# Earlier start of the low-part split for turned queries in the attention phase: opening order, ScalarE copies, VectorE waits

A Trainium2 kernel in raw Bass, reviewed for correctness before it was run.

## The reference

~~~python
import jax, jax.numpy as jnp
from jax import lax
import numpy as np
D_MODEL = 1024
BATCH = 1
SEQ = 2048
DEPTH = 1
ATT_HEADS = 8
ATT_KV_HEADS = 2
HEAD_DIM = 64
ATT_WIDTH = ATT_HEADS * HEAD_DIM
KV_WIDTH = ATT_KV_HEADS * HEAD_DIM
IDX_HEADS = 8
IDX_DIM = 64
TOPK_MAX = 256
Q_BLOCK = 128
ROPE_THETA = 500000.0
ROPE_FRACTION = 4
HG_HEADS = 4
HG_KDIM = 128
HG_VDIM = 128
HG_FWIDTH = HG_HEADS * HG_KDIM
HG_WIDTH = HG_HEADS * HG_VDIM
CHUNK = 64
MIX_WIDTH = ATT_WIDTH + HG_WIDTH
D_FF = ((-(-8 * D_MODEL // 3) + 255) // 256) * 256
NORM_EPS = 1e-6
IN_SPLITS = (ATT_WIDTH, KV_WIDTH, KV_WIDTH, IDX_HEADS * IDX_DIM, IDX_DIM, IDX_HEADS,
             HG_FWIDTH, HG_FWIDTH, HG_WIDTH, HG_WIDTH)
IN_WIDTH = sum(IN_SPLITS)
kernel_name = "hymba_dsa_hgrn2_sandwich_layer"
def rms_norm(x, gain):
    x32 = x.astype(jnp.float32)
    y = x32 * lax.rsqrt(jnp.mean(x32 * x32, axis=-1, keepdims=True) + NORM_EPS)
    return (y * gain.astype(jnp.float32)).astype(x.dtype)
def partial_rope(x, pos):
    d = x.shape[-1]
    rd = d // ROPE_FRACTION
    half = rd // 2
    inv = ROPE_THETA ** (-jnp.arange(half, dtype=jnp.float32) / half)
    ang = pos.astype(jnp.float32)[:, None] * inv[None, :]
    ang = ang.reshape((ang.shape[0],) + (1,) * (x.ndim - 3) + (half,))
    cos = jnp.cos(ang).astype(x.dtype)
    sin = jnp.sin(ang).astype(x.dtype)
    x1 = x[..., :half]
    x2 = x[..., half:rd]
    return jnp.concatenate([x1 * cos - x2 * sin, x2 * cos + x1 * sin, x[..., rd:]], axis=-1)
def split_columns(p):
    pts = []
    acc = 0
    for s in IN_SPLITS[:-1]:
        acc += s
        pts.append(acc)
    return jnp.split(p, pts, axis=-1)
def dsa_attention(q, k, v, qi, ki, wi):
    B, T = q.shape[0], q.shape[1]
    S = k.shape[1]
    topk = min(TOPK_MAX, S // 4)
    nb = T // Q_BLOCK
    key_pos = jnp.arange(S)
    group = ATT_HEADS // ATT_KV_HEADS
    def to_blocks(a):
        return jnp.swapaxes(a.reshape((B, nb, Q_BLOCK) + a.shape[2:]), 0, 1)
    qpos = jnp.arange(T).reshape(nb, Q_BLOCK)
    def block(args):
        qb, qib, wib, tpos = args
        rel = jax.nn.relu(jnp.einsum('bthd,bsd->btsh', qib, ki))
        iscore = jnp.einsum('btsh,bth->bts', rel, wib).astype(jnp.float32)
        causal = key_pos[None, :] <= tpos[:, None]
        iscore = jnp.where(causal[None], iscore, -jnp.inf)
        _, idx = lax.top_k(iscore, topk)
        valid = idx <= tpos[None, :, None]
        ksel = jax.vmap(lambda kk, ii: kk[ii])(k, idx)
        vsel = jax.vmap(lambda vv, ii: vv[ii])(v, idx)
        qg = qb.reshape(B, Q_BLOCK, ATT_KV_HEADS, group, HEAD_DIM)
        s = jnp.einsum('btgrd,btkgd->btgrk', qg, ksel).astype(jnp.float32) * (HEAD_DIM ** -0.5)
        s = jnp.where(valid[:, :, None, None, :], s, -jnp.inf)
        p = jax.nn.softmax(s, axis=-1).astype(v.dtype)
        o = jnp.einsum('btgrk,btkgd->btgrd', p, vsel)
        return o.reshape(B, Q_BLOCK, ATT_WIDTH)
    out = lax.map(block, (to_blocks(q), to_blocks(qi), to_blocks(wi), qpos))
    return jnp.swapaxes(out, 0, 1).reshape(B, T, ATT_WIDTH)
def hgrn2_chunkwise(q, k, v, logf):
    B, T, H, K = q.shape
    V = v.shape[-1]
    nc = T // CHUNK
    def chunks(a):
        return jnp.moveaxis(a.reshape(B, nc, CHUNK, H, a.shape[-1]), 1, 0)
    tri = jnp.tril(jnp.ones((CHUNK, CHUNK), dtype=bool))
    def step(state, inp):
        qc, kc, vc, gc = inp
        b = jnp.cumsum(gc, axis=1)
        o_inter = jnp.einsum('bthk,bhkv->bthv', qc * jnp.exp(b), state)
        diff = b[:, :, None] - b[:, None, :]
        decay = jnp.exp(jnp.where(tri[None, :, :, None, None], diff, -jnp.inf))
        a = jnp.einsum('bthk,bshk,btshk->bhts', qc, kc, decay)
        o_intra = jnp.einsum('bhts,bshv->bthv', a, vc)
        b_last = b[:, -1]
        new_state = jnp.exp(b_last)[..., None] * state + jnp.einsum(
            'bshk,bshv->bhkv', kc * jnp.exp(b_last[:, None] - b), vc)
        return new_state, o_inter + o_intra
    s0 = jnp.zeros((B, H, K, V), jnp.float32)
    _, o = lax.scan(step, s0, (chunks(q), chunks(k), chunks(v), chunks(logf)))
    return jnp.moveaxis(o, 0, 1).reshape(B, T, H, V)
def hgrn2_mixer(hq, hf, hi, hg, lb_param, out_gain, layer):
    B, T = hq.shape[0], hq.shape[1]
    lb = jnp.cumsum(jax.nn.softmax(lb_param.astype(jnp.float32), axis=0), axis=0)[layer]
    f = lb + (1.0 - lb) * jax.nn.sigmoid(hf.astype(jnp.float32))
    logf = jnp.log(f).reshape(B, T, HG_HEADS, HG_KDIM)
    k = (1.0 - f).reshape(B, T, HG_HEADS, HG_KDIM)
    q = jax.nn.silu(hq.astype(jnp.float32)).reshape(B, T, HG_HEADS, HG_KDIM)
    v = hi.astype(jnp.float32).reshape(B, T, HG_HEADS, HG_VDIM)
    o = hgrn2_chunkwise(q, k, v, logf)
    o = rms_norm(o, out_gain.reshape(HG_HEADS, HG_VDIM))
    o = o.reshape(B, T, HG_WIDTH) * jax.nn.silu(hg.astype(jnp.float32))
    return o.astype(hq.dtype)
def setup_inputs(seed: int = 0) -> dict:
    key = jax.random.key(seed)
    ks = jax.random.split(key, 13)
    f32 = jnp.float32
    def w(k, shape, fan_in):
        return jax.random.normal(k, shape, f32) * (fan_in ** -0.5)
    def gain(k, shape):
        return 1.0 + 0.02 * jax.random.normal(k, shape, f32)
    return {
        "x": jax.random.normal(ks[0], (BATCH, SEQ, D_MODEL), f32),
        "norm_pre_mix": gain(ks[1], (DEPTH, D_MODEL)),
        "w_in": w(ks[2], (DEPTH, D_MODEL, IN_WIDTH), D_MODEL),
        "w_out": w(ks[3], (DEPTH, MIX_WIDTH, D_MODEL), MIX_WIDTH),
        "norm_post_mix": gain(ks[4], (DEPTH, D_MODEL)),
        "hg_lower_bound": jax.random.normal(ks[5], (DEPTH + 1, HG_FWIDTH), f32),
        "hg_out_norm": gain(ks[6], (DEPTH, HG_WIDTH)),
        "norm_pre_ffn": gain(ks[7], (DEPTH, D_MODEL)),
        "w_gate": w(ks[8], (DEPTH, D_MODEL, D_FF), D_MODEL),
        "w_up": w(ks[9], (DEPTH, D_MODEL, D_FF), D_MODEL),
        "w_down": w(ks[10], (DEPTH, D_FF, D_MODEL), D_FF),
        "norm_post_ffn": gain(ks[11], (DEPTH, D_MODEL)),
    }
def reference(x, norm_pre_mix, w_in, w_out, norm_post_mix, hg_lower_bound, hg_out_norm,
              norm_pre_ffn, w_gate, w_up, w_down, norm_post_ffn):
    B, T, _ = x.shape
    pos = jnp.arange(T)
    idx_scale = (IDX_HEADS ** -0.5) * (IDX_DIM ** -0.5)
    for l in range(DEPTH):
        h = rms_norm(x, norm_pre_mix[l])
        proj = jnp.einsum('btd,de->bte', h, w_in[l])
        q, k, v, qi, ki, wi, hq, hf, hi, hg = split_columns(proj)
        q = partial_rope(q.reshape(B, T, ATT_HEADS, HEAD_DIM), pos)
        k = partial_rope(k.reshape(B, T, ATT_KV_HEADS, HEAD_DIM), pos)
        v = v.reshape(B, T, ATT_KV_HEADS, HEAD_DIM)
        qi = partial_rope(qi.reshape(B, T, IDX_HEADS, IDX_DIM), pos)
        ki = partial_rope(ki, pos)
        wi = wi * idx_scale
        att_out = dsa_attention(q, k, v, qi, ki, wi)
        hg_out = hgrn2_mixer(hq, hf, hi, hg, hg_lower_bound, hg_out_norm[l], l)
        mix = jnp.einsum('bte,ed->btd', jnp.concatenate([att_out, hg_out], axis=-1), w_out[l])
        x = x + rms_norm(mix, norm_post_mix[l])
        h2 = rms_norm(x, norm_pre_ffn[l])
        ff = jax.nn.silu(jnp.einsum('btd,df->btf', h2, w_gate[l])) * jnp.einsum('btd,df->btf', h2, w_up[l])
        ff = jnp.einsum('btf,fd->btd', ff, w_down[l])
        x = x + rms_norm(ff, norm_post_ffn[l])
    return x
_drawn_inputs = setup_inputs
def setup_inputs(seed=0):
    import zlib
    import numpy as np
    out = dict(_drawn_inputs(seed))
    spreads = {}
    factors = {'norm_post_mix': 3.496,
     'hg_out_norm': 3.459,
     'norm_pre_ffn': 3.443,
     'norm_post_ffn': 4.894}
    for name, (base, spread) in spreads.items():
        noise = np.random.default_rng([zlib.crc32(name.encode()), seed]).standard_normal(out[name].shape)
        drawn = base * np.exp(spread * noise) if base else spread * noise
        out[name] = __import__('jax').numpy.asarray(drawn.astype(out[name].dtype))
    for name, factor in factors.items():
        out[name] = (out[name] * factor).astype(out[name].dtype)
    return out
~~~

## The kernel before

This version passed the check below.

Parts that the change does not touch are left out, as marked.

~~~python
from contextlib import ExitStack
import numpy as np
import concourse.bass as bass
from concourse import mybir
F32 = mybir.dt.float32
F32R = mybir.dt.float32r
BF16 = mybir.dt.bfloat16
ALU = mybir.AluOpType
ACT = mybir.ActivationFunctionType
AX_X = mybir.AxisListType.X
P = 128
T, D = 2048, 1024
NB = T // P
KD = D // P
HEADS, KV, HD = 8, 2, 64
GROUP = HEADS // KV
ATT = HEADS * HD
IH = 8
TOPK = 256
HG, HK = 4, 128
FF = 2816
NF = FF // P
EPS = 1e-6
ROPE = 8
THETA = 500000.0
SPLITS = (512, 128, 128, 512, 64, 8, 512, 512, 512, 512)
Q0, K0, V0, QI0, KI0, WI0, HQ0, HF0, HI0, HG0 = [sum(SPLITS[:n]) for n in range(10)]
IN_W = sum(SPLITS)
CHUNKS = [(HQ0 + 342 * n, 342) for n in range(5)] + [(HQ0 + 1710, 338)] + [(338 * n, 338) for n in range(4)]
NC_IN = len(CHUNKS)
NH_IN = 6
CW = 342
W_AT = [KD * sum(w for _, w in CHUNKS[:n]) for n in range(NC_IN)]
IDX_SCALE = (IH ** -0.5) * (HD ** -0.5)
SM_SCALE = HD ** -0.5
NEG = -1.0e30
TAKEN = -3.0e38
LEVELS = (64, 32, 16, 8, 4, 2, 1)
NM = len(LEVELS) + 1
NL = len(LEVELS)
SB = 512
NS = T // SB
TS = SB // P
# ... lines 44 to 62 left out
class Carried:
    def __init__(self, nc, ctx):
        def sb(name, shape):
            return ctx.enter_context(nc.sbuf_tensor(name, shape, F32))
# ... lines 67 to 73 left out
        self.const_in = ctx.enter_context(nc.semaphore("c_const_in"))
        self.row_in = [ctx.enter_context(nc.semaphore(f"c_row_in{n}")) for n in range(2)]
# ... lines 76 to 88 left out
def project_hgrn_phase(nc, a, proj_d, mix_d, kept):
    HG_COLS, AT_COLS = list(range(NH_IN)), list(range(NH_IN, NC_IN))
    PASSES = [(0, HG_COLS), (0, AT_COLS), (1, HG_COLS), (2, HG_COLS), (2, AT_COLS), (3, HG_COLS),
              (3, AT_COLS), (1, AT_COLS)]
    chunks = [(s, col) for s, cols in PASSES for col in cols]
    NPROD = 4 * len(chunks)
# ... lines 95 to 98 left out
    SLOTS = 9
# ... lines 100 to 113 left out
    NT = len(tiles)
    with ExitStack() as ctx:
        def sb(name, shape, dt=F32):
            return ctx.enter_context(nc.sbuf_tensor(name, shape, dt))
        def psum(name, shape):
            return ctx.enter_context(nc.psum_tensor(name, shape, F32))
        def sem(name):
            return ctx.enter_context(nc.semaphore("p_" + name))
# ... lines 122 to 166 left out
        SA = psum("SA_p", [P, 2, 1024])
        PJ = psum("PJ", [P, 3, 512])
        SD = psum("SD", [P, 512])
# ... lines 170 to 200 left out
        for b in range(NB):
            ends = [begin[b]] + [slot_end(b, k) for k in range(SLOTS)]
            for k, what in enumerate((("hqk", "tail"), ("decay0",), ("decay1",), ("level0",), ("decay2",),
# ... lines 204 to 206 left out
                enter_turns(ends[k], ends[k + 1])
        def pair(key):
            return SA[:, use[key] % 2, :]
        def wait_pair_read(eng, n):
# ... lines 211 to 217 left out
        def linker(eng, step):
# ... lines 219 to 223 left out
            return link
        def heads(ap, n=HG):
            return ap.rearrange("p (h t) -> p h t", h=n)
        def chunk_of(n):
# ... lines 228 to 232 left out
        H_ROW = dict(q=0, f=512, i=1024, g=1536)
        block = ctx.enter_context(nc.Block())
        @block.sync
        def _(sp):
# ... lines 237 to 240 left out
            def load_w(c, u):
                if c >= 1:
                    sp.wait_ge(w_lo_ready, 2 * (c - 1) + u + 1)
                at, half = W_AT[chunks[c][1]], KD // 2 * width(c)
                sp.dma_start(w_raw[:, half_of(c, u)], a["w_in"][:, at + u * half:at + (u + 1) * half]).then_inc(w_in[u], 16)
            def store(n):
                sp.wait_ge(staged, n + 2)
# ... lines 248 to 323 left out
        def _(act):
# ... lines 325 to 336 left out
            def next_hi(c, u):
                act.wait_ge(w_in[u], 16 * (c + 1))
                e = half_of(c, u)
                s.activation(w_hi[:, c % 2, e], w_raw[:, e], ACT.Copy).then_inc(w_hi_ready, 1)
            def highs_behind(n):
                if n % 4 < 2 and chunk_of(n) + 1 < NPROD // 4:
                    next_hi(chunk_of(n) + 1, n % 4)
            def evacuate(n):
# ... lines 345 to 347 left out
                w = width(chunk_of(n))
                s.activation(stage[:, n // 2 % 2, n % 2, 0:w], PJ[:, n % 3, 0:w], ACT.Copy).then_inc(staged, 1)
            def dense(first, end):
                for n in range(first, end):
# ... lines 352 to 358 left out
            def gates(b):
# ... lines 360 to 363 left out
                s.activation(sig[:, 0:2, :], heads(r[:, 0:1024], 2), ACT.Tanh, scale=0.5)
                s.activation(sig[:, 2, :], r[:, H_ROW["g"]:H_ROW["g"] + 512], ACT.Tanh, scale=0.5).then_inc(sig_ready, 1)
            def log_gates(b):
                act.wait_ge(hk_ready, b + 1)
                s.activation(fg[:], fg[:], ACT.Ln).then_inc(logf_ready, 1)
                act.wait_ge(logf_ready, b + 1)
                s.activation(fg_hi[:], fg[:], ACT.Copy).then_inc(fg_hi_ready, 1)
            def opening(b):
                wait_pair_full(act, ("hqk", b))
                s.activation(hqT[:], heads(pair(("hqk", b))[:, 0:512]), ACT.Copy, scale=0.5)
                s.activation(hkT[:], heads(pair(("hqk", b))[:, 512:1024]), ACT.Copy).then_inc(sa_free_act, 1)
                wait_pair_full(act, ("tail", b))
                s.activation(khat[:], pair(("tail", b))[:, 0:512], ACT.Exp).then_inc(sa_free_act, 1)
                if b >= 1:
                    highs_behind(begin[b] - 1)
            def decays(b, h):
                n = HG * b + h
                wait_pair_full(act, (f"decay{h}", b))
                if n >= 2:
                    act.wait_ge(ke_ready, n - 1)
                    act.wait_ge(qe_ready, n - 1)
                s.activation(decay[:, h % 2], heads(pair((f"decay{h}", b)), NM), ACT.Exp).then_inc(sa_free_act, 1)
            def squares(b):
                act.wait_ge(ho_done, HG * (b + 1))
                if b >= 1:
                    act.wait_ge(hg_half, b)
                s.activation(osb[:], heads(SD[:]), ACT.Copy).then_inc(ho_out, 1)
                act.wait_ge(ho_out, b + 1)
                for h in range(HG):
# ... lines 393 to 410 left out
            s.activation(sums[:], am[:].rearrange("p a m t -> p (a m t)")[:, 0:(NM + 1) * P].rearrange("p (m t) -> p m t", t=P),
                         ACT.Copy).then_inc(sums_ready, 1)
            dense(8, 26)
            gates(0)
# ... lines 415 to 599 left out
        def _(pe):
# ... lines 601 to 607 left out
            def product(n):
# ... lines 609 to 615 left out
                for k in range(KD):
                    if i == 0 and k % (KD // 2) == 0:
                        pe.wait_ge(w_lo_ready, 2 * c + k // (KD // 2) + 1)
                    at = k // (KD // 2) * KD // 2 * CW + k % (KD // 2) * w
                    e = slice(at, at + w)
                    t.matmul(out, h_hi[:, k, tok], w_hi[:, u, e], start=(k == 0), stop=False)
                    t.matmul(out, h_hi[:, k, tok], w_lo[:, u, e], start=False, stop=False)
# ... lines 623 to 629 left out
            def opening(b):
                pe.wait_ge(hq_ready, b + 1)
                wait_pair_free(pe, ("hqk", b))
                for j in range(2 * HG):
                    last = t.transpose(pair(("hqk", b))[:, j * P:(j + 1) * P],
                                       (hq if j < HG else hk)[:, j % HG * P:(j % HG + 1) * P], ident[:])
                last.then_inc(sa_full, 1)
# ... lines 637 to 639 left out
                wait_pair_free(pe, ("tail", b))
                t.matmul(pair(("tail", b))[:, 0:512], sums[:, NM, :], fg_hi[:], start=True, stop=False)
                t.matmul(pair(("tail", b))[:, 0:512], sums[:, NM, :], fg_lo[:], start=False, stop=True)\
                 .then_inc(sa_full, 1)
            def decays(b, h):
                key = (f"decay{h}", b)
                wait_pair_free(pe, key)
                for m in range(2):
                    for fg_part, start in ((fg_hi, True), (fg_lo, False)):
                        last = t.matmul(pair(key)[:, 512 * m:512 * (m + 1)], fg_part[:, h * HK:(h + 1) * HK],
                                        sums[:, 4 * m:4 * m + 4, :], start=start, stop=not start)
                last.then_inc(sa_full, 1)
            def levels(b, h):
                pe.wait_ge(qe_ready, HG * b + h + 1)
                pe.wait_ge(ke_ready, HG * b + h + 1)
                wait_pair_free(pe, (f"level{h}", b))
                out = heads(pair((f"level{h}", b)), NM)
                for m in range(NL):
                    last = t.matmul(out[:, m, :], ke[:, h % 2, m, :], qe[:, h % 2, m, :], start=True, stop=True)
                last.then_inc(sa_full, 1)
            def carried(b, h):
                if h == 0 and b >= 1:
                    pe.wait_ge(ho_out, b)
                    wait_pair_read(pe, use["kv", b - 1])
                t.matmul(heads(SD[:])[:, h, :], qe[:, h % 2, NM - 1, :], state[:, b % 2, h, :], start=(h == 0), stop=False)\
                 .then_inc(hs_done, 1)
            def output(b, h):
                pe.wait_ge(am_ready, HG * b + h + 1)
                v = heads(row[:, b % 2, H_ROW["i"]:H_ROW["i"] + 512])
                t.matmul(heads(SD[:])[:, h, :], asum[:, h % 2, :], v[:, h, :], start=False, stop=(h == HG - 1)).then_inc(ho_done, 1)
            def key_values(b):
                key, v = ("kv", b), heads(row[:, b % 2, H_ROW["i"]:H_ROW["i"] + 512])
                pe.wait_ge(khat_ready, b + 1)
                wait_pair_free(pe, key)
                for h in range(HG):
                    last = t.matmul(pair(key)[:, h * HK:(h + 1) * HK], khat[:, h * HK:(h + 1) * HK], v[:, h, :],
                                    start=True, stop=True)
                last.then_inc(sa_full, 1)
# ... lines 678 to 712 left out
EARLY = tuple(range(1, NS)) + (0,)
LAST = NS - 1
GROUPS = [(f, min(f + 4, NF)) for f in range(0, NF, 4)]
NG = len(GROUPS)
HID = 5
NU = 2 * 4 + 4 * NF + 2 * NF
RING = 8
SPLIT_KEPT = (1, 2, 3)
def mixer_phase(nc, a, proj_d, mix_d, x1_d, split_d, out, kept):
    NK = lambda b: (b + 1) * P
    NCH = lambda b: -(-NK(b) // 512)
    pairs_of = lambda b: -(-NK(b) // 1024)
    FIRST_TWO = min(b for b in range(NB) if pairs_of(b) == 2)
    asked, answered = (1, 4, 7), (2, 5, 8)
    SEARCH = {(0, "A"): (0,), (0, "B"): (1,), (1, "A"): (2,), (2, "A"): (3,), (2, "B"): (4,), (3, "A"): (5,), (4, "A"): (6,),
              (4, "B"): (7,), (5, "A"): (8,), (6, "A"): (9,), (6, "B"): (10,), (7, "A"): (11,)}
    LATE_SEARCH = {(3, "B"): (0, 1), (4, "A"): (2,), (4, "B"): (3, 4), (5, "A"): (5,), (5, "B"): (6, 7),
# ... lines 730 to 734 left out
    COUNTS = len(asked)
# ... lines 736 to 739 left out
    OUTS = [(n, i) for pair_of in range(0, TS, 2) for n in range(2) for i in (pair_of, pair_of + 1)]
    for s in range(NS):
        outs = [("out", s, 0, n, i) for n, i in OUTS]
        if s == 0:
            items += [("turn", 0, 0), ("turn", 0, 1)] + outs[:4]
            FIRST = len(items)
# ... lines 746 to 753 left out
        for g, (f0, f1) in enumerate(GROUPS):
# ... lines 755 to 759 left out
            for n in range(2):
                for i in range(TS):
                    items.append(("down", s, g, n, i))
    at = {x: n for n, x in enumerate(items)}
    def ends_up(x, m):
        return x[0] == "up" and x[3] == m and x[4:] in ((1,), (1, 1))
# ... lines 766 to 815 left out
            split_no[u] = len(split_no)
    def keeper(u):
        return home[(units[u][0], 0) + units[u][2:]]
    loads_after, split_step = {}, dict(enumerate((0, 0, 1, 1, 3, 4, 5, 6)))
    for u in range(RING, len(units)):
        freed = unit_last[u - RING]
        loads_after.setdefault(freed, []).append(u)
        again = u > RING and unit_last[u - 1 - RING] == freed
        late = 1 if units[u][0] == "out" and units[u][1] == 0 and units[u][3] == 1 else 0
        split_step[u] = min(max(freed + 2 + late, split_step.get(u - 1, 0) + again), unit_first[u] - 3 + late)
        assert split_step[u] > freed and split_step[u] >= split_step.get(u - 1, 0)
    splits_at, stores_after = {}, {}
    for u, n in split_step.items():
        if u in split_no:
            splits_at.setdefault(n, []).append(u)
        if u in stored_no:
            stores_after.setdefault(n + 2, []).append(u)
    slots, weight = [], {}
    def slot(key, w):
        slots.append(key)
        weight[key] = w
    KEYS_1 = 2
    def openings(b, h):
        if b < 0:
            return [("keys", 0), ("q", 0)]
        if b == 0 and h == KEYS_1:
            return [("keys", 1)]
        if b + 1 < NB and h == HEADS - 1:
            return [("q", b + 1)]
        if b + 2 < NB and h == HEADS - 2:
            return [("qi", b + 2), ("keys", b + 2)]
        return []
    for b in range(NB):
        for c in range(pairs_of(b + 1) if 2 <= b + 1 < NB else 0):
            w = min(1024, NK(b + 1) - 1024 * c) / 1024
            for h in range(IH):
                slot(("i", b, c, h), 1.05 * w)
        slot(("s", b), 1.5)
        head = (23 * NK(b) / 1024 + 8) / HEADS
        for h in range(HEADS):
            shares = (0.4, 0.3, 0.3) if pairs_of(b) == 2 else (0.5, 0.5)
            if h == HEADS - 2 and b + 2 < NB:
                slot(("O", b, 0), 1.0)
            for name, share in zip("ABC", shares):
                slot((name, b, h), head * share)
    BESIDE = {"half": 0.5, "turn": 0.5, "gap": 0.5}
    PARTS_FROM = slots.index(("A", 0, 0))
    fills, done = {}, 0
    for s in range(-1, NS - 1):
        def first_slot(b):
            return slots.index(("s", b))
        window = slots[first_slot(TS * (s + 1)):(first_slot(TS * (s + 2)) if s + 2 < NS else len(slots))]
        last = at["out", s + 1, 0, 0, 0] - 1
        if s < 0:
            window = window[PARTS_FROM:]
# ... lines 871 to 883 left out
    with ExitStack() as ctx:
        def sb(name, shape, dt=F32):
            return ctx.enter_context(nc.sbuf_tensor(name, shape, dt))
        def sb_two(name, shape, raw_name, raw_shape):
            at = -(-nc.sbuf_base // 32) * 32
            rounded = sb(name, shape, F32R)
            return rounded, nc.alloc_sbuf_tensor_at(raw_name, raw_shape, F32, offset=at)
        def psum(name, shape):
            return ctx.enter_context(nc.psum_tensor(name, shape, F32))
        def sem(name):
            return ctx.enter_context(nc.semaphore("m_" + name))
# ... lines 895 to 897 left out
        V = sb("V", [P, NB, KV * HD])
        qT = sb("qT", [P, 2, HEADS, P], F32R)
        qiT = sb("qiT", [P, 2, IH, P], F32R)
        score = sb("score", [P, T + 8])
        bias = sb("bias", [P, 2, T], BF16)
# ... lines 903 to 940 left out
        SA = psum("SA", [P, 2, 1024])
        SC = psum("SC", [P, 512])
        PJ = psum("PJ_d", [P, 3, 512])
# ... lines 944 to 946 left out
        rows_ready, value0_ready = sem("rows_ready"), sem("value0_ready")
        hi_out = sem("hi_out")
        doubled = {"q": sem("q_doubled"), "qi": sem("qi_doubled")}
        sa_full = sem("sa_full")
# ... lines 951 to 977 left out
        out_stored = [sem(f"out_stored{n}") for n in range(TS)]
        use, reader, pt_order, idx_order, hi_order = {}, [], {}, {}, {}
        def enter(key, who):
            use[key] = len(reader)
            reader.append(who)
        def enter_openings(b, h):
            for key in openings(b, h):
                hi_order[key] = len(hi_order)
                enter(key, "dve")
                if key[0] == "qi":
# ... lines 988 to 1016 left out
        TAIL = (done, len(items))
        enter_items(*TAIL)
        def pair(key):
            return SA[:, use[key] % 2, :]
        def rows_of(key):
            return HD if key[0] == "keys" else P
        def of_parity(ap, odd):
            return ap.rearrange("p (j two) t -> p j two t", two=2)[:, :, odd, :]
        highs_upto = []
        for key in hi_order:
            highs_upto.append((highs_upto[-1] if highs_upto else 0) + (1 if key[0] == "keys" else 2))
        pair_read = []
        counts = {"act": 0, "dve": 0}
# ... lines 1030 to 1053 left out
        def turned_at(x):
            return pair(x) if x[0] == "gap" else PJ[:, piece[x] % 3, :]
        def acc_of(s):
            return acc if s + 1 < NS else acc_last
# ... lines 1058 to 1063 left out
        LAST_STEP = len(items) + 4
        def linker(eng, step):
# ... lines 1066 to 1070 left out
            return link
        def heads(ap, n):
            return ap.rearrange("p (h t) -> p h t", h=n)
        E0, E1, E2, L0, L1 = 2, 3, 4, 0, 1
        X_HOME, BACK_HOME = (E0, E1, L0, L1), (E2, L0, L1, E2)
        HALF_AT = {s: n % 2 * (KD // 2) for n, s in enumerate(EARLY)}
        def mix_home(i):
            return (E0, E1)[i % 2]
        root_order = [("mix", 0), ("mix", 1), ("x1", 0), ("x1", 1), ("mix", 2), ("mix", 3), ("x1", 2), ("x1", 3),
                      ("ff", 0), ("ff", 1), ("ff", 2), ("ff", 3)]
        root_user = [({"mix": x1_ready, "x1": xn_ready, "ff": out_ready}[what], i) for what, i in root_order]
        def share_of(i):
            return (share_a, share_b)[i // 2][:, i % 2, :]
        def wait_summed(eng, s, i):
            if added_later(s):
                eng.wait_ge(share_added, TS * (s - 1) + i + 1)
            else:
                wait_piece_read(eng, ("out", s, 0, 1, i))
        def root_no(s, what, i):
            return 12 * s + root_order.index((what, i))
        def mix_slot(b):
            return (pt_order[b + 1, 0, 0] + 1) % 2 if b + 1 < NB else 0
        block = ctx.enter_context(nc.Block())
        @block.sync
        def _(sp):
            def load_att(b):
                if b >= 2:
                    wait_pair_full(sp, ("q", b - 2))
                if b == 2:
                    sp.wait_ge(value0_ready, 1)
                sp.dma_start(row[:, b % 2, 0:HQ0], proj_d[b * P:(b + 1) * P, 0:HQ0]).then_inc(row_in[b % 2], 16)
            def store(b):
                sp.wait_ge(att_half, b + 1)
                sp.dma_start(mix_d[b * P:(b + 1) * P, 0:ATT], pT[:, mix_slot(b), :]).then_inc(stored, 16)
            def load_unit(u):
                kind = units[u][0]
                if u >= RING:
                    wait_piece(sp, items[unit_last[u - RING]])
                if u - RING in stored_no:
                    sp.wait_ge(split_stored[u % RING], 16 * stored_no[u - RING])
                if u not in split_no:
                    first = keeper(u)
                    sp.wait_ge(split_stored[first % RING], 16 * stored_no[first])
                    at = kept_at[(kind,) + units[u][2:]]
                    sp.dma_start(w_two[:, u % RING].bitcast(F32), split_d[at]).then_inc(w_in[u % RING], 16)
                    return
                to = w_raw[:, u % RING, :]
                if kind == "up":
                    f, m, half = units[u][2:]
                    c0 = m * D + half * SB
                    sp.dma_start(to, a["w_gu"][f, :, c0:c0 + SB]).then_inc(w_in[u % RING], 16)
                else:
                    g, n, j = units[u][2:]
                    k = 4 * g + j
                    src = a["w_down" if kind == "down" else "w_out"]
                    sp.dma_start(to, src[k * P:(k + 1) * P, n * SB:(n + 1) * SB]).then_inc(w_in[u % RING], 16)
            def store_split(u):
                sp.wait_ge(w_lo_ready, split_no[u] + 1)
                at = kept_at[(units[u][0],) + units[u][2:]]
                sp.dma_start(split_d[at], w_two[:, u % RING].bitcast(F32)).then_inc(split_stored[u % RING], 16)
            def load_halves(s):
                if EARLY.index(s) >= 2:
# ... lines 1133 to 1269 left out
        def _(pool):
            g = nc.gpsimd
            link = linker(pool, pool_step)
            def prep(b):
                turned_rows(g, pool, link, kept, kept.rt, b)
                r = row[:, b % 2, :]
                if b >= 4:
                    pool.wait_ge(rel_read, idx_order[b - 2, pairs_of(b - 2) - 1, IH - 1] + 1)
                g.tensor_copy(V[:, b, :], r[:, V0:V0 + KV * HD])
                g.tensor_scalar(wis[:, b % 2, :], r[:, WI0:WI0 + IH], IDX_SCALE, None, ALU.mult)\
                    .then_inc(rows_ready, 1)
            g.tensor_copy(V[:, 0, :], row[:, 0, V0:V0 + KV * HD]).then_inc(value0_ready, 1)
            prep(1)
            link(g.memset(mhalf[:], -0.5))
            g.iota(iota8[:], [[1, 8]], base=0, channel_multiplier=0,
                   allow_small_or_imprecise_dtypes=True).then_inc(iota_ready, 1)
            def root(n):
                c = slice(n % 12, n % 12 + 1)
                pool.wait_ge(ss_ready, n + 1)
                if n >= 12:
# ... lines 1290 to 1307 left out
                fill(("s", b))
                for h in range(HEADS):
                    if h == HEADS - 2:
                        fill(("O", b, 0))
                    fill(("A", b, h))
                    fill(("B", b, h))
                    if h == HEADS - 2 and 2 <= b + 1 < NB:
                        pool.wait_ge(left_ready, b)
                        g.partition_all_reduce(left_all[:], left[:], P, bass.bass_isa.ReduceOp.max).then_inc(left_max, 1)
                    fill(("C", b, h))
            for n in range(TAIL[0], LAST_STEP):
                step(n)
        @block.scalar
        def _(act):
            s_ = nc.scalar
            def high(key):
                what, b = key
                wait_pair_full(act, key)
                if what == "keys":
                    s_.activation(KT[0:HD, :, b * P:(b + 1) * P], heads(pair(key)[0:HD, 0:3 * P], 3), ACT.Copy)\
                      .then_inc(hi_out, 1)
                else:
                    to, scale = (qT, -SM_SCALE) if what == "q" else (qiT, 1.0)
                    for odd in range(2):
                        of = heads(pair(key)[odd * HD:(odd + 1) * HD, 0:4 * P], 4)
                        s_.activation(of_parity(to[(1 - odd) * HD:(2 - odd) * HD, 0], odd), of, ACT.Copy, scale=scale)
                        s_.activation(of_parity(to[odd * HD:(odd + 1) * HD, 0], odd), of, ACT.Copy, scale=scale)\
                          .then_inc(hi_out, 1)
            def double(b, h):
                for key in openings(b, h):
                    if key[0] != "keys":
                        to = qT if key[0] == "q" else qiT
                        wait_pair_read(act, use[key])
                        s_.activation(to[HD:P, 1], to[0:HD, 1].bitcast(F32), ACT.Copy).then_inc(doubled[key[0]], 1)
            def idx(b, c, h):
                w = min(1024, NK(b) - 1024 * c)
                n = idx_order[b, c, h]
                wait_pair_full(act, ("idx", b, c, h))
                if n >= 2:
                    act.wait_ge(rel_read, n - 1)
                s_.activation(rel[:, n % 2, 0:w], pair(("idx", b, c, h))[:, 0:w], ACT.Relu).then_inc(sa_free_act, 1)
            def count(t, k):
                if 2 <= t < NB and k in asked:
                    act.wait_ge(mid_ready, COUNTS * (t - 2) + asked.index(k) + 1)
                    s_.activation(bias[:, t % 2, 0:NK(t)], score[:, 0:NK(t)], ACT.Sign, bias=mid[:, 0:1], scale=-1.0,
                                  accum_out=act_cnt[:]).then_inc(counted, 1)
            def softmax(b, h):
                if pairs_of(b) == 2:
                    act.wait_ge(nmx_ready, HEADS * (b - FIRST_TWO) + h + 1)
                else:
                    wait_pair_read(act, use["att", b, h, 0])
                pr = prob[:, h % 2, 0:NK(b)]
                s_.activation(pr, pr, ACT.Exp, bias=nmx[:, h:h + 1], scale=-1.0,
                              accum_out=den[:, h:h + 1]).then_inc(prob_ready, 1)
            def turned_probs(b, h, p):
                wait_pair_full(act, ("pT", b, h, p))
                for c in range(2 * p, min(2 * p + 2, NCH(b))):
# ... lines 1365 to 1368 left out
                    if b >= 1 and m - pt_order[b, 0, 0] < 2 and m % 2 == mix_slot(b - 1):
                        act.wait_ge(stored, 16 * b)
                    s_.activation(pT[:, m % 2, 0:w], pair(("pT", b, h, p))[:, 512 * (c % 2):512 * (c % 2) + w], ACT.Copy)\
                      .then_inc(pt_ready, 1)
            def split_unit(u):
                act.wait_ge(w_in[u % RING], 16 * (u // RING + 1))
                s_.activation(w_hi[:, u % RING, :], w_raw[:, u % RING, :], ACT.Copy).then_inc(w_hi_ready, 1)
            def square(n, i):
                wait(act, ss_ready, n - 1)
                wait(act, rstd_ready, n - 11)
                s_.activation(act_up[:, n % 2, :].bitcast(BF16), acc_of(n // 12)[:, i, :], ACT.Square, scale=D ** -0.5,
                              accum_out=ss[:, n % 12:n % 12 + 1]).then_inc(ss_ready, 1)
            def turned_high(x, k0, k1):
                if x[0] == "gap":
                    wait_pair_full(act, x)
                else:
                    wait_piece(act, x)
                s_.activation(h_hi[:, k0:k1, x[2] * P:(x[2] + 1) * P], heads(turned_at(x), k1 - k0), ACT.Copy)\
                  .then_inc(h_hi_ready, 1)
            def evict(x):
# ... lines 1389 to 1397 left out
                to = acc[:, i, :] if x[0] == "part" else acc_of(s)[:, i, :]
                s_.activation(to[:, half * 512:(half + 1) * 512], PJ[:, piece[x] % 3, :], ACT.Copy).then_inc(pj_act, 1)
            def tanh(x):
                s, f = x[1:3]
# ... lines 1402 to 1404 left out
                wait(act, hid_lo_ready, NF * s + f - 1)
                s_.activation(act_up[:, f % 2, :], PJ[:, piece[bank_of(x)] % 3, :], ACT.Tanh, scale=0.5).then_inc(tanh_ready, 1)
            def step(n):
                x, y = item_at(n), item_at(n - 1)
# ... lines 1409 to 1415 left out
                    square(root_no(s, "mix", i), i)
                if last_out(n - 4):
                    s, i = item_at(n - 4)[1], item_at(n - 4)[4]
                    act.wait_ge(x1_ready, TS * s + i + 1)
                    square(root_no(s, "x1", i), i)
                if last_down(n - 2):
                    s, i = item_at(n - 2)[1], item_at(n - 2)[4]
                    wait_piece_read(act, item_at(n - 2))
                    square(root_no(s, "ff", i), i)
                if x[0] == "half":
                    turned_high(x, HALF_AT[x[1]], HALF_AT[x[1]] + KD // 2)
                if x[0] == "turn":
                    turned_high(x, 0, KD // 2)
                if x[0] == "gap":
                    if x[2] == 0:
                        wait_summed(act, x[1], TS - 1)
                    turned_high(x, 0, KD)
                for u in splits_at.get(n, []):
                    split_unit(u)
            def fill(key):
                for n in range(*fills.get(key, (0, 0))):
                    step(n)
            for key in openings(-1, 0):
                high(key)
            double(-1, 0)
            for b in range(NB):
                for c in range(pairs_of(b + 1) if 2 <= b + 1 < NB else 0):
                    for h in range(IH):
                        idx(b + 1, c, h)
                        fill(("i", b, c, h))
                softmax(b, 0)
                fill(("s", b))
                for h in range(HEADS):
                    for key in openings(b, h):
                        high(key)
                        if key[0] == "qi":
                            fill(("O", b, 0))
                    fill(("A", b, h))
                    turned_probs(b, h, 0)
                    fill(("B", b, h))
                    if h + 1 < HEADS:
                        softmax(b, h + 1)
                    if pairs_of(b) == 2:
                        turned_probs(b, h, 1)
                        fill(("C", b, h))
                    for k in search(b, h, "B"):
                        count(b + 1, k)
                    double(b, h)
            for n in range(TAIL[0], LAST_STEP):
                step(n)
        @block.vector
        def _(dve):
            v = nc.vector
            link = linker(dve, dve_step)
            v.memset(sign[:, 0:1], -1.0)
            v.memset(sign[:, 1:2], 1.0)
            v.memset(goal[:, 0:1], -TOPK - 0.5)
            v.memset(goal[:, 1:2], TOPK + 0.5)
            v.memset(act_sign[:, 0:1], 1.0)
            link(v.memset(act_sign[:, 1:2], -1.0))
            def low(key):
                what, b = key
                dve.wait_ge(hi_out, highs_upto[hi_order[key]])
                if what == "keys":
                    cols = slice(b * P, (b + 1) * P)
                    v.tensor_tensor(KT[HD:P, :, cols], heads(pair(key)[0:HD, 0:3 * P], 3),
                                    KT[0:HD, :, cols].bitcast(F32), ALU.subtract).then_inc(sa_free_dve, 1)
                else:
                    to = qT if what == "q" else qiT
                    if what == "q" and b >= 1:
                        dve.wait_ge(doubled["q"], b)
                    if what == "qi" and b >= 3:
                        dve.wait_ge(doubled["qi"], b - 2)
                    for odd in range(2):
                        at = slice(odd * HD, (odd + 1) * HD)
                        last = v.scalar_tensor_tensor(of_parity(to[0:HD, 1], odd), heads(pair(key)[at, 0:4 * P], 4),
                                                      -SM_SCALE if what == "q" else 1.0,
                                                      of_parity(to[at, 0], odd).bitcast(F32), ALU.mult, ALU.subtract)
                    last.then_inc(sa_free_dve, 1)
            def accumulate(b, c, h):
                w = min(1024, NK(b) - 1024 * c)
                to = score[:, 1024 * c:1024 * c + w]
                n = idx_order[b, c, h]
                wait_pair_read(dve, use["idx", b, c, h])
                x, wi = rel[:, n % 2, 0:w], wis[:, b % 2, h:h + 1]
                if h == 0:
                    ins = v.tensor_scalar(to, x, wi, None, ALU.mult)
                else:
                    ins = v.scalar_tensor_tensor(to, x, wi, to, ALU.mult, ALU.add)
                ins.then_inc(rel_read, 1)
                dve.wait_ge(rel_read, n + 1)
            def halve(t):
                link(v.tensor_scalar(mid[:], ends[:, 0:1], ends[:, 1:2], 0.5, ALU.add, ALU.mult))
                link(v.tensor_scalar(bias[:, t % 2, 0:NK(t)], score[:, 0:NK(t)], mid[:, 0:1], None, ALU.is_gt, ALU.add,
                                     accum_out=cnt[:]))
                link(v.scalar_tensor_tensor(side[:], sign[:], cnt[:, 0:1], goal[:], ALU.mult, ALU.is_gt))
                link(v.copy_predicated(ends[:], side[:], mid[:].broadcast_to([P, 2])))
            def ask(t):
                v.tensor_scalar(mid[:], ends[:, 0:1], ends[:, 1:2], 0.5, ALU.add, ALU.mult).then_inc(mid_ready, 1)
            def answer(t, k):
# ... lines 1516 to 1524 left out
            def topk_part(t, part):
                own = slice(t * P, (t + 1) * P)
                if t >= NB:
                    return
# ... lines 1529 to 1571 left out
            def scores(b, h):
# ... lines 1573 to 1577 left out
                for p in range(pairs_of(b)):
                    key = ("att", b, h, p)
                    w = min(1024, NK(b) - 1024 * p)
                    cols = slice(1024 * p, 1024 * p + w)
                    wait_pair_full(dve, key)
                    least = mnp[:, h, p:p + 1] if pairs_of(b) == 2 else nmx[:, h:h + 1]
                    v.tensor_tensor_reduce(prob[:, h % 2, cols], pair(key)[:, 0:w], bias[:, b % 2, cols], 1.0,
                                           -TAKEN, ALU.add, ALU.min, least).then_inc(sa_free_dve, 1)
                if pairs_of(b) == 2:
                    wait_pair_read(dve, use[key])
                    v.tensor_tensor(nmx[:, h:h + 1], mnp[:, h, 0:1], mnp[:, h, 1:2], ALU.min).then_inc(nmx_ready, 1)
            def attention_half(b):
                dve.wait_ge(pv_done, pt_order[b, HEADS - 1, NCH(b) - 1] + 1)
                link(v.reciprocal(rden[:], den[:]))
                v.tensor_tensor(pT[:, mix_slot(b), :].rearrange("p (h d) -> p h d", d=HD),
                                SC[:].rearrange("p (h d) -> p h d", d=HD),
                                rden[:].unsqueeze(2).broadcast_to([P, HEADS, HD]), ALU.mult).then_inc(att_half, 1)
            def split_unit(u):
                dve.wait_ge(w_hi_ready, split_no[u] + 1)
                v.tensor_tensor(w_lo[:, u % RING, :], w_raw[:, u % RING, :], w_hi[:, u % RING, :].bitcast(F32), ALU.subtract).then_inc(w_lo_ready, 1)
            def turned_low(x, k0, k1):
                dve.wait_ge(h_hi_ready, h_order[x] + 1)
                tok = slice(x[2] * P, (x[2] + 1) * P)
                v.tensor_tensor(h_lo[:, k0:k1, tok], heads(turned_at(x), k1 - k0),
                                h_hi[:, k0:k1, tok].bitcast(F32), ALU.subtract)\
                 .then_inc(h_lo_ready, 1)
# ... lines 1604 to 1720 left out
        def _(pe):
# ... lines 1722 to 1854 left out
            for b in range(NB):
                if 2 <= b + 1 < NB:
                    wait_pair_read(pe, use["keys", b + 1])
                    pe.wait_ge(doubled["qi"], b)
                    for c in range(pairs_of(b + 1)):
                        for h in range(IH):
                            idx(b + 1, c, h)
                            fill(("i", b, c, h))
                wait_pair_read(pe, use["keys", b])
                pe.wait_ge(doubled["q"], b + 1)
                scores(b, 0)
# ... lines 1866 to 1894 left out
def build(nc, a, out):
    proj_d = nc.dram_tensor("proj_d", [T, IN_W], F32, kind="Internal").ap()
    mix_d = nc.dram_tensor("mix_d", [T, D], F32, kind="Internal").ap()
# ... lines 1898 to 1900 left out
    x1_d = nc.dram_tensor("x1_d", [T, D], F32, kind="Internal").ap()
    split_d = nc.dram_tensor("split_d", [NU, P, 2, SB], F32, kind="Internal").ap()
    mixer_phase(nc, a, proj_d, mix_d, x1_d, split_d, out, kept)
    ctx.close()
_INS = ["x", "norm_pre_mix", "w_in", "w_out", "norm_post_mix", "hg_lower_bound", "hg_out_norm",
        "norm_pre_ffn", "w_gu", "w_down", "norm_post_ffn"]
def kernel(**inputs):
# ... lines 1908 to 1918 left out
    a = {n: nc.dram_tensor(f"in_{n}", v.shape, mybir.dt.from_np(v.dtype), kind="ExternalInput").ap()
         for n, v in arrays.items()}
    out = nc.dram_tensor("out_y", (1, T, D), F32, kind="ExternalOutput").ap()
# ... lines 1922 to 1925 left out
~~~

## The change

The change shortens the path from a transposed query block in PSUM to its rounded high part and its residual. ScalarE now reads PSUM once per head parity and signals each parity. VectorE starts the first parity's residual while ScalarE rounds the second. The copy into the opposite partition half comes from SBUF afterwards, in `other_half`, off that path. The first opening turns `("q", 0)` before `("keys", 0)`, and the reload of row slot 0 gains a matching wait.

~~~diff
--- before.py
+++ after.py
@@ -836,9 +836,9 @@
         weight[key] = w
     KEYS_1 = 2
     def openings(b, h):
         if b < 0:
-            return [("keys", 0), ("q", 0)]
+            return [("q", 0), ("keys", 0)]
         if b == 0 and h == KEYS_1:
             return [("keys", 1)]
         if b + 1 < NB and h == HEADS - 1:
             return [("q", b + 1)]
@@ -1096,8 +1096,9 @@
             def load_att(b):
                 if b >= 2:
                     wait_pair_full(sp, ("q", b - 2))
                 if b == 2:
+                    wait_pair_full(sp, ("keys", 0))
                     sp.wait_ge(value0_ready, 1)
                 sp.dma_start(row[:, b % 2, 0:HQ0], proj_d[b * P:(b + 1) * P, 0:HQ0]).then_inc(row_in[b % 2], 16)
             def store(b):
                 sp.wait_ge(att_half, b + 1)
@@ -1328,12 +1329,17 @@
                       .then_inc(hi_out, 1)
                 else:
                     to, scale = (qT, -SM_SCALE) if what == "q" else (qiT, 1.0)
                     for odd in range(2):
-                        of = heads(pair(key)[odd * HD:(odd + 1) * HD, 0:4 * P], 4)
-                        s_.activation(of_parity(to[(1 - odd) * HD:(2 - odd) * HD, 0], odd), of, ACT.Copy, scale=scale)
-                        s_.activation(of_parity(to[odd * HD:(odd + 1) * HD, 0], odd), of, ACT.Copy, scale=scale)\
+                        at = slice(odd * HD, (odd + 1) * HD)
+                        s_.activation(of_parity(to[at, 0], odd), heads(pair(key)[at, 0:4 * P], 4), ACT.Copy, scale=scale)\
                           .then_inc(hi_out, 1)
+            def other_half(key):
+                to = qT if key[0] == "q" else qiT
+                act.wait_ge(hi_out, highs_upto[hi_order[key]])
+                for odd in range(2):
+                    s_.activation(of_parity(to[(1 - odd) * HD:(2 - odd) * HD, 0], odd),
+                                  of_parity(to[odd * HD:(odd + 1) * HD, 0], odd).bitcast(F32), ACT.Copy)
             def double(b, h):
                 for key in openings(b, h):
                     if key[0] != "keys":
                         to = qT if key[0] == "q" else qiT
@@ -1436,8 +1442,9 @@
                 for n in range(*fills.get(key, (0, 0))):
                     step(n)
             for key in openings(-1, 0):
                 high(key)
+            other_half(("q", 0))
             double(-1, 0)
             for b in range(NB):
                 for c in range(pairs_of(b + 1) if 2 <= b + 1 < NB else 0):
                     for h in range(IH):
@@ -1447,8 +1454,10 @@
                 fill(("s", b))
                 for h in range(HEADS):
                     for key in openings(b, h):
                         high(key)
+                        if key[0] != "keys":
+                            other_half(key)
                         if key[0] == "qi":
                             fill(("O", b, 0))
                     fill(("A", b, h))
                     turned_probs(b, h, 0)
@@ -1474,10 +1483,10 @@
             v.memset(act_sign[:, 0:1], 1.0)
             link(v.memset(act_sign[:, 1:2], -1.0))
             def low(key):
                 what, b = key
-                dve.wait_ge(hi_out, highs_upto[hi_order[key]])
                 if what == "keys":
+                    dve.wait_ge(hi_out, highs_upto[hi_order[key]])
                     cols = slice(b * P, (b + 1) * P)
                     v.tensor_tensor(KT[HD:P, :, cols], heads(pair(key)[0:HD, 0:3 * P], 3),
                                     KT[0:HD, :, cols].bitcast(F32), ALU.subtract).then_inc(sa_free_dve, 1)
                 else:
@@ -1487,8 +1496,9 @@
                     if what == "qi" and b >= 3:
                         dve.wait_ge(doubled["qi"], b - 2)
                     for odd in range(2):
                         at = slice(odd * HD, (odd + 1) * HD)
+                        dve.wait_ge(hi_out, highs_upto[hi_order[key]] - 1 + odd)
                         last = v.scalar_tensor_tensor(of_parity(to[0:HD, 1], odd), heads(pair(key)[at, 0:4 * P], 4),
                                                       -SM_SCALE if what == "q" else 1.0,
                                                       of_parity(to[at, 0], odd).bitcast(F32), ALU.mult, ALU.subtract)
                     last.then_inc(sa_free_dve, 1)
~~~

## The check

The check is the build for the chip, then a run in the instruction-level simulator with its race detector on. The run must end, and the outputs must be finite and agree with the reference within bounds. The ways it can end:

A. it passes
B. a data race: two accesses to the same memory (SBUF, PSUM or DRAM) that nothing orders, a PSUM bank conflict among them
C. a semaphore race: a wait that different increments can meet, or an increment or clear that is not ordered with a wait and can change what the wait sees
D. deadlock or hang: instructions wait on each other for ever, whether the build finds the cycle, the simulator stops, or the run times out
E. NaN or inf turns up in an output or on the way
F. wrong values: finite, but they differ from the reference by more than the check allows
G. a read of memory that was never written or still holds another tile's data, or an access out of bounds
H. the build refuses the kernel: no space, an operand or instruction that the hardware rules do not allow, or a check of the builder such as low-precision accumulation
I. the chip stops the program with an error

## The review, before the run

**Count on `hi_out`.** `highs_upto` still adds 2 for a query key and 1 for keys, and `high` still makes two increments per query key, now one per activation. With the new order q0 ends at 2 and keys0 at 3. VectorE waits for `highs_upto[hi_order[key]] - 1 + odd`, which is 1 then 2 for q0. Only ScalarE increments `hi_out`, in order, so no other increment can meet a wait. For odd 0 the awaited activation wrote exactly the `to[0:64, 0]` even heads that VectorE subtracts.

**PSUM pair release.** `sa_free_dve` is raised by the second `scalar_tensor_tensor`, which has waited for both activations. `other_half` reads only SBUF. When PE sees the pair as free, both engines have finished with it.

**`qT`/`qiT` plane 0.** `other_half` writes even heads at partitions 64:128 and odd heads at 0:64. VectorE may still be reading even heads at 0:64 and odd heads at 64:128. The elements are disjoint, though interleaved by head. `h_hi` already has this kind of interleaving between ScalarE and VectorE. The same-engine read after write is covered by `act.wait_ge(hi_out, highs_upto[hi_order[key]])`, which ScalarE's own earlier instructions satisfy, so it cannot hang.

**PE reading the opposite halves.** These activations carry no increment. `double` follows on ScalarE in every path and increments `doubled`. PE waits `doubled["q"], b + 1` before `scores(b, 0)` and `doubled["qi"], b` before `idx`. The old first activation of each parity also had no increment, so nothing new is assumed.

**Reuse by the next block.** `high` waits for the pair to be full, and PE's transposes come after its earlier score matmuls. VectorE's earlier reads of plane 0 end before `double` passes `wait_pair_read(act, use[key])`. VectorE's write to plane 1 still waits for `doubled`, and for at least the first `hi_out` increment, which carries the PE ordering. Moving the `doubled` wait ahead adds no cycle, because it names an earlier block.

**Row slot 0.** `load_att(2)` overwrites row slot 0. `("q", 0)` full no longer implies the keys transpose is done. The added `wait_pair_full(sp, ("keys", 0))` restores that, and the total required is again two filled pairs. For b = 3, keys 1 open at (0, 2) and q 1 at (0, 7). For later blocks `qi` and keys open a block before q. The existing wait suffices there.

**Swapped use numbers.** q0 takes use 0 and keys0 use 1. ScalarE iterates `openings(-1, 0)`. PE and VectorE loops at that point are not shown. A hard-coded order there would break the counts, but the shared helper makes that unlikely. Row 0 appears ready at block entry, since Pool copies `row[:, 0, V0:...]` with no wait, so q0 should not have relied on a wait inside the keys opening.

**Shapes and numerics.** Source and destination are both [64, 4, 128] views starting at partitions 0 or 64. The output is still F32R, as the matmul needs. Copying an already rounded value rounds to itself, and the scale is applied once, in `high`. The local `at` in `high` hides the outer dictionary only there.

**Least trusted place.** VectorE can read `pair(key)[0:64, 0:512]` while ScalarE reads `pair(key)[64:128, 0:512]`. These share one bank, and the old full wait kept them apart. The Trainium skill's "PSUM — Partial Sum Buffer" page says two engines collide within a bank and 32-partition quadrant, reads against reads included, and that different quadrants of one bank run clean. Here the quadrants are 0–1 against 2–3, and both accesses are reads. Only a detector that takes the whole bank regardless of partition, and counts two reads, would object.

Chances: A 78%, B 13%, C 2%, D 2%, E 0.5%, F 2%, G 1%, H 1%, I 0.5%.

Forecast: A

## The result

The version passed the check. It also gave the right result on a Trainium2 chip.

## An earlier try

An earlier version of this change failed with a data race:

~~~text
RaceCondition: Single-core race (core 0)
WRITE(xt) without proper synchronization with prior op READ(xt) which is PE instruction #5061, but this WRITE is only synchronized with PE instructions through #5060. The current op is SDMA packets on HWDGE queue of SP (qSPDynamicHW) engines 0,1,2,3,4,5,6,7,8,9,10,11,12,13,14,15 (#217 on engine 0).
Prior Instruction I-21142 :  PE Matmult out=[dt.float32@SA_set+1024:[[2048, 64], [1, 128]]] in=[dt.float32@ident_set:[[128, 128], [1, 128]], dt.float32@xt_set+512:[[3072, 128], [1, 64]]] start_tensor_calc=True stop_tensor_calc=True is_transpose=True tile_size=(128, 64) tile_position=(0, 0) 
Current Instruction I-9663 :  SP DMACopy wait:S[m_value0_ready]>=1 out=[dt.float32@xt_set:[[3072, 128], [1, 1352]]] in=[dt.float32@proj_d_set+870400:[[3400, 128], [1, 1352]]] queue=qSPDynamicHW mode=Copy oob_is_err=True cce_op=AluOpType.bypass single_packet=False ant_dge_precooked=True  update:S[c_row_in0]+=16
~~~

From that version to this one:

~~~diff
--- before.py
+++ after.py
@@ -1091,18 +1091,19 @@
         def mix_slot(b):
             return (pt_order[b + 1, 0, 0] + 1) % 2 if b + 1 < NB else 0
         block = ctx.enter_context(nc.Block())
         @block.sync
         def _(sp):
             def load_att(b):
                 if b >= 2:
                     wait_pair_full(sp, ("q", b - 2))
                 if b == 2:
+                    wait_pair_full(sp, ("keys", 0))
                     sp.wait_ge(value0_ready, 1)
                 sp.dma_start(row[:, b % 2, 0:HQ0], proj_d[b * P:(b + 1) * P, 0:HQ0]).then_inc(row_in[b % 2], 16)
             def store(b):
                 sp.wait_ge(att_half, b + 1)
                 sp.dma_start(mix_d[b * P:(b + 1) * P, 0:ATT], pT[:, mix_slot(b), :]).then_inc(stored, 16)
             def load_unit(u):
                 kind = units[u][0]
                 if u >= RING:
                     wait_piece(sp, items[unit_last[u - RING]])
~~~

## Which parts matter

Each of these was run through the same check:

- the change without its part at lines 1100 to 1100 (from `sp.wait_ge(value0_ready, 1)`) of the kernel before: failed with a data race ("RaceCondition: Single-core race (core 0) / WRITE(xt) without proper synchronization with prior op READ(xt) which is PE instruction #5061, but this WRITE is only synchronized with PE instructions through #5060. The current op is SDMA packets on HWDGE queue of SP (qSPDynamicHW) engines 0,1,2,3,4,5,6,7,8,9,10,11,12,13,14,15 (#217 on engine 0). / Prior Instruction I-21142 :  PE Matmult out=[dt.float32@SA_set+1024:[[2048, 64], [1, 128]]] in=[dt.float32@ident_set:[[128, 128], [1, 128]], dt.float32@xt_set+512:[[3072, 128], [1, 64]]] start_tensor_calc=True stop_")
- the change without its part at lines 1478 to 1491 (from `dve.wait_ge(hi_out, highs_upto[hi_order[key]])`) of the kernel before: passed the check

## Why

**Row slot 0.** This is the place that broke in an earlier try. `load_att(b)` overwrites `row[:, b % 2, 0:HQ0]` after `wait_pair_full(sp, ("q", b - 2))`. In the old opening order, `[("keys", 0), ("q", 0)]`, PE turned the keys first, so a full q pair also meant that the keys' transposes were done. With `[("q", 0), ("keys", 0)]` it no longer does.

The race report can be tied to the code by its offsets. The DMA reads `proj_d_set+870400`, which is 256 × 3400, so it loads row 2·P and is `load_att(2)`. It writes 1352 columns, which is `HQ0`, starting at offset 0, which is slot 0. The prior read starts at offset 512, which is `K0`, and takes 64 columns, one key head. The DMA was ordered only "through #5060", one PE instruction short. That read is a transpose of the block-0 keys.

The line `wait_pair_full(sp, ("keys", 0))` under `if b == 2` closes it. The earlier try without the line failed, and so did this version with only that line left out, which is the same code, with the same message as far as it is printed. The message also shows the transpose writing `SA_set+1024`. That is the second pair and agrees with keys 0 now having use number 1.

One block is enough for the extra wait. Keys 1 open at head 2 of block 0 and q 1 at head 7. From block 2 on, `("qi", b + 2), ("keys", b + 2)` open at head `HEADS - 2` of block b, one block before the matching q.

**Per-parity wait on `hi_out`.** A query key still makes two increments, so the `highs_upto` count of 2 holds. For q 0 the waits are 1 and 2, and for keys 0 the wait is 3. The first wait covers `to[at, 0]` for parity 0, exactly what VectorE subtracts there. The version with the old single wait kept in `low` also passed, so the split is not needed for correctness. An off-by-one too low in `highs_upto[hi_order[key]] - 1 + odd` would let VectorE read a half not yet rounded. That was not run.

**One PSUM bank, two readers.** With the split wait, VectorE can read `pair(key)[0:64, 0:512]` while ScalarE reads `pair(key)[64:128, 0:512]`. Those 512 fp32 values are one bank, in quadrants 0–1 and 2–3. The simulator accepted this, and the chip run gave the right result. The pair is released by `last.then_inc(sa_free_dve, 1)`, which follows both waits. `other_half` reads only SBUF.

**Opposite halves of plane 0.** `other_half` waits for `highs_upto[hi_order[key]]`, so both source halves are written before the copy. Its copies carry no increment. PE is held by `pe.wait_ge(doubled["q"], b + 1)` and `pe.wait_ge(doubled["qi"], b)`, and `double` comes after `other_half` in ScalarE's order. Had `double` been placed before it, PE could have started without the second copy; that was not run.

**Not settled.** No run leaves out the wait inside `other_half`, so it is not shown whether the detector would object without it. No run isolates the bank sharing. The bodies of `wait_pair_full`, `wait_pair_read` and PE's opening loops are not printed, so their behaviour is inferred from the pass and from the report.

## On a chip

This version gave the right result on a Trainium2 chip, so little is left open beyond timing that this run may not have met. The overlap of ScalarE and VectorE reads in one bank rests on the Trainium skill's "PSUM — Partial Sum Buffer" page, which reports that two engines on different quadrants of one bank run clean.

## The review in hindsight

The forecast of A was right. The deciding step was the paragraph on row slot 0: "`("q", 0)` full no longer implies the keys transpose is done. The added `wait_pair_full(sp, ("keys", 0))` restores that". The earlier try and the run with that line left out both fail with the race this step describes. The review also worked out by block why no further load needs the same wait.

Most of its doubt went to the shared bank, with 13% on B. It closed that by quadrants, and the pass agrees with this. The version with the old single wait, which removes that overlap, passed as well, so the runs neither blame nor single out this place.

It left the PE and VectorE loops for the first opening as unlikely to have a fixed order, since those lines are left out. The report fits the reading that PE follows the shared helper: the keys' transpose, #5061, comes just after #5060, the last PE instruction that the DMA's waits cover. The address `SA_set+1024` alone would not show this, because `pair` takes it from `use` whatever order PE follows.

## What to carry to other kernels

When the order of two producers on one in-order engine is swapped, look for every wait that named the later one and silently covered the earlier one. Here a DMA reusing a row buffer waited, of PE's transposes, on q's alone, and after the swap it raced with the keys' transpose until it also waited for that. When two engines are allowed to read one PSUM bank together, check the 32-partition quadrants: the skill page reports collisions within a bank and quadrant, reads against reads included, and clean runs across different quadrants.
